# A change to a kernel

A Trainium2 kernel in Tile for eight cores. Each change is traced through the code before it is run; then its result is given, and at the end why.

## The inputs

From the reference program:

~~~python
D_MODEL = 2048
BATCH = 1
SEQ = 256
DEPTH = 2
SB_HEADS = 8
SB_HEAD_DIM = 128
SB_WIDTH = SB_HEADS * SB_HEAD_DIM
QUERY_BLOCK = 128
SSM_WIDTH = D_MODEL // 4
SSM_GROUP = 16
SSM_GROUPS = SSM_WIDTH // SSM_GROUP
SSM_STATE = 64
SCAN_CHUNK = 128
DT_MIN = 1e-3
DT_MAX = 1e-1
MEM_TOKENS = 256
MEM_HEADS = 4
MEM_HEAD_DIM = 128
MEM_WIDTH = MEM_HEADS * MEM_HEAD_DIM
N_BRANCHES = 3
IN_WIDTH = 3 * SB_WIDTH + SSM_WIDTH + MEM_WIDTH + N_BRANCHES * D_MODEL
D_FF = ((8 * D_MODEL + 3 * 256 - 1) // (3 * 256)) * 256
DN_ALPHA = (2 * DEPTH) ** 0.25
DN_BETA = (8 * DEPTH) ** -0.25
LN_EPS = 1e-5
kernel_name = "hybrid_sb_s5_mem_deepnorm"
~~~

The reference program's inputs, by name, type and shape, before any split over the cores:

~~~text
x: bfloat16 [1, 256, 2048]
mem: bfloat16 [1, 256, 2048]
w_in: bfloat16 [2, 2048, 10240]
b_in: bfloat16 [2, 10240]
sb_w_out: bfloat16 [2, 1024, 2048]
ssm_lambda_re: bfloat16 [2, 32, 64]
ssm_lambda_im: bfloat16 [2, 32, 64]
ssm_log_dt: bfloat16 [2, 32]
ssm_b_re: bfloat16 [2, 32, 64, 16]
ssm_b_im: bfloat16 [2, 32, 64, 16]
ssm_c_re: bfloat16 [2, 32, 16, 64]
ssm_c_im: bfloat16 [2, 32, 16, 64]
ssm_d: bfloat16 [2, 512]
ssm_w_glu: bfloat16 [2, 512, 1024]
ssm_w_out: bfloat16 [2, 512, 2048]
mem_w_kv: bfloat16 [2, 2048, 1024]
mem_w_out: bfloat16 [2, 512, 2048]
w_o: bfloat16 [2, 2048, 2048]
ln1_g: bfloat16 [2, 2048]
ln1_b: bfloat16 [2, 2048]
ffn_w_gate_up: bfloat16 [2, 2048, 11264]
ffn_w_down: bfloat16 [2, 5632, 2048]
ln2_g: bfloat16 [2, 2048]
ln2_b: bfloat16 [2, 2048]
~~~

## The kernel

This version passes the check below. Parts that the changes do not touch are left out, as marked.

~~~python
from contextlib import ExitStack
import concourse.bass as bass
import concourse.tile as tile
from concourse import mybir
BF = mybir.dt.bfloat16
F32 = mybir.dt.float32
I32 = mybir.dt.int32
AL = mybir.AluOpType
AF = mybir.ActivationFunctionType
X = mybir.AxisListType.X
ALL = ("core_a", "core_b", "hbm")
GROUPS = [list(range(8))]
D = 2048
ALPHA = 4.0 ** 0.25
EPS = 1e-5
FF = 5632
FFC = 704
TWO_PI = 6.2831845
INV_2PI = 0.15915494309189535
MAGIC = 12582912.0
SCALE = 128.0 ** -0.5
def input_shard_spec():
# ... lines 23 to 38 left out
def kernel(tc, ins, outs):
    nc = tc.nc
    V, S, PE, G, SP = nc.vector, nc.scalar, nc.tensor, nc.gpsimd, nc.sync
    out = outs[0][0]
    pid = nc.partition_id()
    head = pid % 4
    half = pid // 4
    with (
        nc.allow_non_contiguous_dma(reason="small parameter loads"),
        tc.sbuf_pool(name="const", bufs=1) as cp,
        tc.sbuf_pool(name="wts", bufs=1) as wp,
        tc.sbuf_pool(name="act", bufs=1) as ap,
        tc.sbuf_pool(name="tmp", bufs=2) as tp,
        tc.psum_pool(name="acc", bufs=6) as pacc,
        tc.psum_pool(name="ptr", bufs=2) as ptr,
    ):
        ctx = ExitStack()
        EN = mybir.EngineType
        ctx.enter_context(tc.manual_schedule(engines={EN.PE, EN.DVE, EN.Activation}))
        bulk = []
        DEPTH = 3
        def load1(dst, src):
            i = SP.dma_start(out=dst, in_=src)
            if len(bulk) >= DEPTH:
                tc.add_manual_dep(
                    i.ins, bulk[-DEPTH].ins.name,
                    mybir.DependencyInfo(mybir.DependencyClass.Sync, mybir.DependencyReason.DATA),
                    reason="few loads in flight",
                )
            bulk.append(i)
        def load(dst, src, step=None):
            n = dst.shape[1]
            step = step or n
            for k in range(0, n, step):
                load1(dst[:, k:k + step], src[:, k:k + step])
        RING = 32
        opened = []
        def exchange(dst, src, stream, **pattern):
            reads = "reduce" in pattern
            with tc.collective(replica_groups=GROUPS, shared_outs=[dst], shared_ins=[src] if reads else [],
                               sems=2 if opened else RING, stream=stream) as cc:
                opened.append(cc)
                inc = cc.remote_dma_broadcast_einops(dst, src, remote_sem=cc.sems[0], local_sem=cc.sems[1], **pattern)
                own = nc.gpsimd.remote_dma_broadcast_local_sem_inc
                if reads:
                    cc.wait_inc(cc.sems[1], own, acquire=[dst])
                    cc.wait_inc(cc.sems[0], inc, acquire_for_writing=[src])
                else:
                    cc.wait_inc(cc.sems[1], own, acquire_for_writing=[src])
                    cc.wait_inc(cc.sems[0], inc, acquire=[dst])
        def acc(name="acc"):
            return pacc.tile([128, 512], F32, name=name, tag="acc")
        xnat = ap.tile([128, 4, D], BF, name="xnat", tag="hbuf")
        boot = wp.tile([128, 2, 4096], BF, name="boot", tag="wdn")
        memT = boot[:, 0, :].rearrange("p (b c) -> p b c", b=16)
        for h in range(2):
            for n in range(0, D, 1024):
                load1(xnat[:, h, n:n + 1024], ins["x"][0, h * 128:h * 128 + 128, n:n + 1024])
        ident = cp.tile([128, 128], BF, name="ident")
        G.memset(ident[:], 1.0)
        G.affine_select(out=ident[:], in_=ident[:], pattern=[[-1, 128]], compare_op=AL.is_equal,
                        fill=0.0, base=0, channel_multiplier=1)
        mth = cp.tile([128, 128], F32, name="mth")
        G.memset(mth[:], 1.0)
        G.affine_select(out=mth[:], in_=mth[:], pattern=[[-1, 128]], compare_op=AL.is_gt,
                        fill=-1.0, base=0, channel_multiplier=1)
        jvi = cp.tile([128, 42], I32, name="jvi")
        G.iota(jvi[:, 0:9], pattern=[[1, 9]], base=0, channel_multiplier=0)
        G.iota(jvi[:, 9:42], pattern=[[1, 33]], base=-1, channel_multiplier=0)
        jv = cp.tile([128, 42], F32, name="jv")
        same = cp.tile([128, 16, 8], F32, name="same")
        G.memset(same[:], 1.0 / D)
        G.affine_select(out=same[:], in_=same[:], pattern=[[-8, 16], [0, 8]], compare_op=AL.is_ge,
                        fill=0.0, base=0, channel_multiplier=1)
        G.affine_select(out=same[:], in_=same[:], pattern=[[8, 16], [0, 8]], compare_op=AL.is_ge,
                        fill=0.0, base=7, channel_multiplier=-1)
        erow = cp.tile([1, 129], F32, name="erow")
        G.memset(erow[:, 0:128], 1.0)
        G.memset(erow[:, 128:129], 4.0 * EPS)
        nhalf = cp.tile([128, 1], F32, name="nhalf")
        V.memset(nhalf[:], -0.5)
        ones = cp.tile([128, 1], F32, name="ones")
        V.memset(ones[:], 1.0)
        warm = cp.tile([128, 1], F32, name="warm")
        S.activation(warm[:], ones[:], AF.Exp)
        W = [dict(), dict()]
        def win(l):
            return ins["w_in"][l].rearrange("(k p) e -> p k e", p=128)
        def load_u(l):
            t = W[l]["u"] = wp.tile([128, 16, 64], BF, name="wu", tag="wu")
            load(t[:], win(l)[:, :, bass.ds(pid * 64 + 3072, 64)])
        def load_qkv(l, which):
            if "qkv" not in W[l]:
                W[l]["qkv"] = wp.tile([128, 3, 16, 128], BF, name="wqkv", tag="wqkv")
            for t in which:
                load(W[l]["qkv"][:, t], win(l)[:, :, bass.ds(pid * 128 + 1024 * t, 128)], 8)
        def load_kv(l):
            t = W[l]["kv"] = wp.tile([128, 16, 128], BF, name="wkv", tag="wkv")
            load(t[:], ins["mem_w_kv"][l].rearrange("(p k) e -> p k e", k=16))
        def load_qm(l):
            t = W[l]["qm"] = wp.tile([128, 16, 128], BF, name="wqm", tag="wqm")
            load(t[:], win(l)[:, :, bass.ds(head * 128 + 3584, 128)], 8)
        def load_gate(l, b):
            t = W[l][f"g{b}"] = wp.tile([128, 16, 256], BF, name=f"wg{b}", tag=f"wg{b}")
            load(t[:], win(l)[:, :, bass.ds(pid * 256 + 4096 + 2048 * b, 256)], 4)
        def load_small(l):
            w = W[l]
            blk = ap.tile([128, 40, 256], BF, name="wsmall", tag="hbuf")
            w["glu"] = blk[0:64, 0:8, :]
            glu = ins["ssm_w_glu"][l].rearrange("(r p) e -> p r e", p=64)
            load(blk[0:64, 0:8, 0:128], glu[:, :, bass.ds(head * 128, 128)])
            load(blk[0:64, 0:8, 128:256], glu[:, :, bass.ds(head * 128 + 512, 128)])
            w["sb"] = blk[:, 8:16, :]
            load(w["sb"], ins["sb_w_out"][l].rearrange("(k p) e -> p k e", p=128), 4)
            w["mem"] = blk[:, 20:24, :]
            load(w["mem"], ins["mem_w_out"][l].rearrange("(k p) e -> p k e", p=128))
            w["ssm"] = blk[:, 16:20, :]
            load(w["ssm"], ins["ssm_w_out"][l].rearrange("(k p) e -> p k e", p=128))
            w["o"] = blk[:, 24:40, :].rearrange("p (j n) e -> p j (n e)", j=2)
            for j in range(2):
                for n in range(0, D, 1024):
                    load1(w["o"][:, j, n:n + 1024], ins["w_o"][l][j * 128:j * 128 + 128, n:n + 1024])
        def load_gu(l, blocks, parts=(0, 1)):
            src = ins["ffn_w_gate_up"][l].rearrange("(k p) e -> p k e", p=128)
            for b in blocks:
                if b < 2:
                    for i in parts:
                        n = ("gate", "up")[i]
                        t = W[l][f"{n}{b}"] = wp.tile([128, 16, 256], BF, name=f"w{n}{b}", tag=("wga", "wg")[b] + str(i))
                        load(t[:], src[:, :, bass.ds(pid * FFC + FF * i + 256 * b, 256)], 4)
                else:
                    t = W[l]["gu2"] = wp.tile([128, 16, 384], BF, name="wgu2", tag="wqkv")
                    for i in range(2):
                        load(t[:, :, 192 * i:192 * i + 192], src[:, :, bass.ds(pid * FFC + FF * i + 512, 192)], 4)
        def load_down(l):
            t = W[l]["down"] = wp.tile([128, 6, D], BF, name="wdown", tag="wdn")
            src = ins["ffn_w_down"][l]
            for i in range(5):
                for n in range(0, D, 1024):
                    load1(t[:, i, n:n + 1024], src[i * 128:i * 128 + 128, n:n + 1024])
            load1(t[0:64, 5, :], src[640:704, :])
        P = [dict(), dict()]
        srow = cp.tile([4, 2 * 128 + 2], BF, name="srow")
        brow = boot[0:4, 1, :].rearrange("p (i c) -> p i c", i=2)
        cn = cp.tile([64, 2, 2, 2, 64], BF, name="cn")
        prow = boot[32:34, 1, 0:1536].rearrange("l (r p) -> l r p", r=12)
        col = cp.tile([128, 24], F32, name="col")
        lnp = cp.tile([128, 4, 2, 256], BF, name="lnp")
        LN = ("ln1_g", "ln2_g", "ln1_b", "ln2_b")
# ... lines 188 to 195 left out
        def load_params():
# ... lines 197 to 202 left out
            G.dma_start(out=prow[:, 11, 0:64], in_=ins["ssm_d"][:, :])
        def load_ln():
            for i, n in enumerate(LN):
                for l in range(2):
                    src = ins[n][l].rearrange("(c f) -> c f", c=8).unsqueeze(0).to_broadcast([16, 8, 256])
                    G.dma_start(out=lnp[:, i, l, :], in_=src)
                    P[l][n] = lnp[:, i, l]
        def load_xr():
            for h in range(2):
                xa[h] = ap.tile([128, 256], BF, name="xr", tag=f"xa{h}")
                src = ins["x"][0, bass.ds(pid * 16 + 128 * h, 16), :].rearrange("t (c f) -> (t c) f", c=8)
                G.dma_start(out=xa[h][:], in_=src)
        def prep_params():
            t = ptr.tile([128, 1024], BF, name="prt", tag="tr")
            for r in range(12):
                n = 64 if r in (0, 11) else 128
                PE.transpose(t[0:n, 2 * r:2 * r + 2], prow[:, r, 0:n], ident[32:34, 32:34])
            S.copy(col[0:64, :], t[0:64, 0:24])
            S.copy(col[64:128, 2:22], t[64:128, 2:22])
            G.tensor_scalar(col[:, 10:22], col[:, 10:22], 0.5, None, AL.mult)
            c = lambda r, l, n=128: col[0:n, 2 * r + l:2 * r + l + 1]
            for l in range(2):
                P[l].update(b_u=c(0, l, 64), b_q=c(1, l), b_k=c(2, l), b_v=c(3, l), b_qm=c(4, l), d=c(11, l, 64),
                            b_g=[[c(5 + 2 * b + j, l) for j in range(2)] for b in range(3)])
        pw = cp.tile([128, 3, 4, 9], F32, name="pw")
        cs = cp.tile([128, 2, 4, 42], F32, name="cs")
        sinS = cp.tile([128, 2, 4, 33], F32, name="sinS")
        bb = cp.tile([128, 2, 4, 16], F32, name="bb")
        mg = cp.tile([128, 4, 9], F32, name="mg")
        shared = {"pf": "mt2", "turns": "mt0", "tag": "me0", "tbg": "me1", "tav": "apt0", "tbv": "apt1",
                  "bd": "mt1"}
        f = lambda nm, shape, dt=F32: tp.tile(shape, dt, name=f"sp_{nm}", tag=shared.get(nm, f"sp_{nm}"), bufs=1)
        tables = {}
        def table_tiles(l, E):
            sw = tp.tile([128, 2, 2, 8, 64], BF, name="sw", tag="part", bufs=1)
            bd = f("bd", [128, 2, 2, 2, 64], BF)
            ck = cp.tile([128, 2, 2, 9, 64], BF, name="ck", tag="s_ck")
            decay = cp.tile([128, 2, 2, 17], F32, name="decay", tag="s_decay")
            tables[l] = sw, bd, ck, decay
            for t in (sw, ck, bd, decay):
                E.memset(t[:], 0.0)
        def prep_scalars():
            drow = f("drow", [4, 2, 64], BF)
            V.tensor_copy(drow[:], srow[:, 256:258].unsqueeze(2).to_broadcast([4, 2, 64]))
            t = ptr.tile([128, 1024], BF, name="srt", tag="tr")
# ... lines 248 to 266 left out
            def wrap(x):
                n = tp.tile([128, 4, 42], F32, name="sp_wr", tag="ath0", bufs=1)
                n = n[:, :, 0:x.shape[2]]
                V.tensor_scalar(n, x, MAGIC, None, AL.add)
                V.tensor_scalar(n, n, MAGIC, None, AL.subtract)
                V.tensor_sub(x, x, n)
# ... lines 273 to 315 left out
        def prep_tables(l):
            p = P[l]
            L = slice(2 * l, 2 * l + 2)
# ... lines 319 to 322 left out
            p["decay"] = decay
            def cplx(E, nm, dst, n, xr, xi, ar_, ai_, op):
                ta, tb = f("ta" + nm, [128, 2, 9, 16]), f("tb" + nm, [128, 2, 9, 16])
                E.tensor_tensor(ta[:, :, 0:n], xr, ar_, AL.mult)
                E.tensor_tensor(tb[:, :, 0:n], xi, ai_, AL.mult)
                for g in range(2):
                    for q in range(2):
                        c0 = (2 * q + g) * 16
                        E.tensor_tensor(dst[g * 64:g * 64 + 64, q, :, c0:c0 + 16],
                                        ta[g * 64:g * 64 + 64, q, 0:n], tb[g * 64:g * 64 + 64, q, 0:n], op)
            pk = lambda i, n: pw[:, i, L, 0:n].unsqueeze(3).to_broadcast([128, 2, n, 16])
            ex = lambda a, n: a.unsqueeze(2).to_broadcast([128, 2, n, 16])
            br_, bi_ = ex(bb[:, 0, L], 8), ex(bb[:, 1, L], 8)
            cplx(G, "g", sw[:, :, 0], 8, br_, bi_, pk(0, 8), pk(1, 8), AL.subtract)
            cplx(G, "g", sw[:, :, 1], 8, br_, bi_, pk(1, 8), pk(0, 8), AL.add)
            if l == 0:
                V.tensor_copy(cn[:, :, :, 1, :], cn[:, :, :, 0, :])
            cc_ = f("cc", [128, 2, 2, 16])
            for r in range(2):
                ct = ptr.tile([128, 1024], BF, name="ct", tag="tr")
                PE.transpose(ct[:, 0:64], cn[:, r, l].rearrange("a d p -> a (d p)"), ident[0:64, 0:64])
                cv = ct[:, 0:64].rearrange("n (q g c) -> n q g c", q=2, g=2)
                for g in range(2):
# ... lines 346 to 358 left out
            wt = cp.tile([128, 16, 128], BF, name="wt", tag="s_wt")
            for hh in range(2):
                tps = ptr.tile([128, 1024], BF, name="wtp", tag="tr")
                for i in range(8):
                    n = hh * 8 + i
                    q, r, kk = n // 8, (n // 4) % 2, n % 4
                    PE.transpose(tps[:, i * 128:(i + 1) * 128],
                                 sw[:, q, r, 2 * kk:2 * kk + 2, :].rearrange("n a c -> n (a c)"), ident[:])
                S.copy(wt[:, hh * 8:hh * 8 + 8, :].rearrange("a b c -> a (b c)"), tps[:])
            p["wt"] = wt
            kps = acc("kps")
            n = 0
            for q in range(2):
# ... lines 372 to 375 left out
            kp = cp.tile([128, 4, 64], BF, name="kp", tag="s_kp")
            kv_ = kps[:].rearrange("n (kk b c) -> n kk b c", kk=4, b=2)
            V.tensor_copy(kp[0:64], kv_[0:64, :, 0, :])
            V.tensor_copy(kp[64:128], kv_[64:128, :, 1, :])
            p["kp"] = kp
        def XT(xT, k):
            return xT[:, :, (k % 2) * 8 + k // 2, :]
        def transpose_x(h):
            xT = ap.tile([128, 8, 16, 16], BF, name=f"xT{h}", tag=f"xT{h}", bufs=2)
            for j, copy in enumerate((S.copy if h else V.tensor_copy, S.copy)):
                t = ptr.tile([128, 1024], BF, name="xt", tag="tr")
                for c in range(8):
                    k = 2 * c + j
                    PE.transpose(t[:, c * 128:(c + 1) * 128], xnat[:, h, k * 128:(k + 1) * 128], ident[:])
                copy(xT[:, :, j * 8:j * 8 + 8, :].rearrange("p r c t -> p c r t"),
                     t[:].rearrange("p (c r t) -> p c r t", c=8, r=8))
            return xT
        def transpose_mem(h):
            for b, copy in enumerate((S.copy, S.copy)):
                t = ptr.tile([128, 1024], BF, name="xt", tag="tr")
                for i in range(8):
                    PE.transpose(t[:, i * 128:(i + 1) * 128], xnat[:, 2 + h, b * 8 + i::16], ident[:])
                copy(memT[:, b * 8:b * 8 + 8, h * 128:(h + 1) * 128], t[:].rearrange("p (a c) -> p a c", a=8))
        xa = [None, None]
        class MemKV:
            def __init__(s, l):
                s.l = l
            def mm(s):
                ps = acc("kvps")
                for k in range(16):
                    PE.matmul(ps[:, 0:256], W[s.l]["kv"][:, k, :], memT[:, k, :], start=k == 0, stop=k == 15)
                mine = ap.tile([128, 256], BF, name="kvm", tag="lxo")
                S.copy(mine[:], ps[:, 0:256])
                s.every = ap.tile([128, 8, 256], BF, name="kva", tag="recv")
                exchange(s.every[:], mine[:], "kv", repeat="R p f -> S p R f")
            def sel(s):
                l = s.l
                sel = ap.tile([128, 2, 256], BF, name="kvs", tag="kvs")
                V.tensor_copy(sel[:, 0:1, :], s.every[:, bass.ds(head, 1), :])
                V.tensor_copy(sel[:, 1:2, :], s.every[:, bass.ds(head + 4, 1), :])
                km = cp.tile([128, 256], BF, name=f"km{l}")
                G.tensor_copy(km[:], sel[:, 0, :])
                vm = cp.tile([128, 2, 128], BF, name=f"vm{l}")
                t = ptr.tile([128, 1024], BF, name="vmt", tag="tr")
                for b in range(2):
                    PE.transpose(t[:, b * 128:(b + 1) * 128], sel[:, 1, b * 128:(b + 1) * 128], ident[:])
                S.copy(vm[:].rearrange("p a b -> p (a b)"), t[:, 0:256])
                P[l]["km"], P[l]["vm"] = km, vm
        class Layer:
            def __init__(s, l):
                s.l, s.w, s.p = l, W[l], P[l]
                s.kT = ap.tile([128, 256], BF, name="kT", tag="kT")
                s.vn = ap.tile([128, 2, 128], BF, name="vn", tag="vn")
                s.last = None
        class Mix:
            def __init__(s, L, h, xT):
                s.L, s.l, s.h, s.xT, s.p, s.w = L, L.l, h, xT, L.p, L.w
                s.out = ap.tile([128, 256], BF, name="mixo", tag=f"mixo{h}")
                s.gt = ap.tile([128, 3, 2, 128], BF, name="gt", tag=f"gt{h}")
            def t(s, nm, shape, dt=F32):
                return tp.tile(shape, dt, name=nm, tag=nm, bufs=1)
            def th(s, nm, shape, dt=F32):
                return tp.tile(shape, dt, name=nm, tag=f"{nm}{s.h}", bufs=1)
            def u(s):
                s.u2 = u2 = tp.tile([128, 128], BF, name="u2", tag=f"u2{s.h}", bufs=1)
                ups = acc("ups")
                for k in range(16):
                    PE.matmul(ups[0:64, 0:128], s.w["u"][:, k, :], XT(s.xT, k), start=k == 0, stop=k == 15)
                S.activation(u2[0:64, :], ups[0:64, 0:128], AF.Identity, bias=s.p["b_u"])
                S.activation(u2[64:128, 1:128], ups[0:64, 0:127], AF.Identity, bias=s.p["b_u"])
                V.memset(u2[64:128, 0:128:8], 0.0)
            def sps(s):
                u2, p, h = s.u2, s.p, s.h
                sps = acc("sps")
                for q in range(2):
                    for r in range(2):
                        for kk in range(4):
                            c0 = (r * 2 + q) * 16
                            PE.matmul(sps[:, c0:c0 + 16], p["wt"][:, (q * 2 + r) * 4 + kk, :], u2[:, 7 - 2 * kk::8],
                                      start=kk == 0, stop=kk == 3)
                rot = lambda a, i: a[:, :, 16 * h + i:16 * h + i + 16]
                cosb = lambda i: rot(p["cos"], i).unsqueeze(1).to_broadcast([128, 2, 2, 16])
                sin = lambda r, i: rot(p["sinS"][:, r], i)
                m1, m2 = s.t("ss_m1", [128, 2, 2, 17]), s.t("ss_m2", [128, 2, 2, 16])
                sx = s.t("ss_sx", [128, 2, 2, 16])
                gt = tp.tile([128, 2, 2, 17], F32, name="ss_g", tag="ss_g", bufs=2)
                S.copy(sx[:].rearrange("n r q j -> n (r q j)"), sps[:, 0:64])
                if h == 0:
                    V.memset(m1[:, :, :, 0:1], 0.0)
                else:
                    V.tensor_copy(m1[:, :, :, 0:1], s.L.last[:, :, :, 16:17])
                V.tensor_tensor(m1[:, :, :, 1:17], sx[:], cosb(1), AL.mult)
                for r in range(2):
                    V.tensor_mul(m2[:, r], sx[:, 1 - r], sin(r, 1))
                V.tensor_add(m1[:, :, :, 1:17], m1[:, :, :, 1:17], m2[:])
                fl = lambda t: t[:].rearrange("n r q j -> n (r q j)")
                V.tensor_tensor_scan(fl(gt), fl(p["decay"]), fl(m1), 0.0, AL.mult, AL.add)
                s.L.last = gt
                V.tensor_tensor(sx[:], gt[:, :, :, 0:16], cosb(0), AL.mult)
                for r in range(2):
                    V.tensor_mul(m2[:, r], gt[:, 1 - r, :, 0:16], sin(r, 0))
                s.hp = s.th("ss_hp", [128, 2, 2, 16], BF)
                V.tensor_sub(s.hp[:], sx[:], m2[:])
            def yps(s):
                u2, p, hp = s.u2, s.p, s.hp
                yps = acc("yps")
                yv = yps[0:64, 0:128].rearrange("n (j t) -> n j t", t=8)
                uv = u2[:].rearrange("n (j t) -> n j t", t=8)
                for kk in range(4):
                    k = 2 * kk
                    PE.matmul(yv[:, :, k:8], p["kp"][:, kk, :], uv[:, :, 0:8 - k], start=kk == 0, stop=False)
                for t in range(8):
                    for q in range(2):
                        for r in range(2):
                            PE.matmul(yv[:, :, t], p["ck"][:, q, r, t + 1, :], hp[:, r, q, :], start=False,
                                      stop=t == 7 and q == 1 and r == 1)
                y, th = (s.th(f"gl_{n}", [64, 128]) for n in ("y", "th"))
                y2 = s.t("gl_y2", [64, 128])
                V.scalar_tensor_tensor(y[:], u2[0:64, :], p["d"], yps[0:64, 0:128], AL.mult, AL.add)
                V.tensor_mul(y2[:], y[:], y[:])
                V.tensor_scalar(y2[:], y2[:], 0.044715, 1.0, AL.mult, AL.add)
                V.tensor_mul(y2[:], y2[:], y[:])
                S.activation(th[:], y2[:], AF.Tanh, scale=0.7978845608028654)
                s.y, s.gth = y, th
            def gelu(s):
                y, th = s.y, s.gth
                gm = ap.tile([64, 128], BF, name="gm", tag=f"gm{s.h}")
                V.scalar_tensor_tensor(gm[:], th[:], 1.0, y[:], AL.add, AL.mult)
                s.ga = ap.tile([64, 8, 128], BF, name="ga", tag=f"ga{s.h}")
                exchange(s.ga[:], gm[:], f"g{s.h}", repeat="R p f -> S p R f")
            def glu(s):
                w = s.w["glu"]
                gs = s.t("gs", [64, 8, 64], BF)
                V.tensor_copy(gs[:], s.ga[:, :, bass.ds(half * 64, 64)])
                pa, pb = acc("gpa"), acc("gpb")
                for dst, c0 in ((pb, 128), (pa, 0)):
                    for r in range(8):
                        PE.matmul(dst[:, 0:64], w[:, r, c0:c0 + 128], gs[:, r, :], start=r == 0, stop=r == 7)
                th = s.t("gth", [128, 64])
                S.activation(th[:], pb[:, 0:64], AF.Tanh, scale=0.25)
                V.scalar_tensor_tensor(s.out[:, 192:256], th[:], 1.0, pa[:, 0:64], AL.add, AL.mult)
            def send(s):
                s.all = ap.tile([128, 8, 256], BF, name="sg", tag=f"sg{s.h}")
                exchange(s.all[:], s.out[:], f"s{s.h}", repeat="R p f -> S p R f")
            def proj(s, t):
                ps = acc("qk")
                for k in range(16):
                    PE.matmul(ps[:, 0:128], s.w["qkv"][:, t, k, :], XT(s.xT, k), start=k == 0, stop=k == 15)
                return ps[:, 0:128]
            def k(s):
                S.activation(s.L.kT[:, s.h * 128:(s.h + 1) * 128], s.proj(1), AF.Identity, bias=s.p["b_k"])
            def q(s):
                s.qT = s.th("qT", [128, 128], BF)
                S.activation(s.qT[:], s.proj(0), AF.Identity, bias=s.p["b_q"])
            def v(s):
                s.vT = s.th("vT", [128, 128], BF)
                S.activation(s.vT[:], s.proj(2), AF.Identity, bias=s.p["b_v"])
            def vt(s):
                t = ptr.tile([128, 1024], BF, name="vt", tag="tr")
                PE.transpose(t[:, 0:128], s.vT[:], ident[:])
                S.copy(s.L.vn[:, s.h, :], t[:, 0:128])
            def zmm(s):
                n = 128 * (s.h + 1)
                zp = acc("zp")
                PE.matmul(zp[:, 0:n], s.qT[:], s.L.kT[:, 0:n], start=True, stop=True)
                s.a = a = s.th("ath", [128, 256])
                S.activation(a[:, 0:n], zp[:, 0:n], AF.Tanh, scale=0.5 * SCALE)
            def zd(s):
                n = 128 * (s.h + 1)
                a, pt = s.a, s.th("apt", [128, 258])
                V.tensor_tensor(a[:, n - 128:n], a[:, n - 128:n], mth[:], AL.min)
                V.tensor_scalar(a[:, 0:n], a[:, 0:n], -0.5, 0.5, AL.mult, AL.add)
                V.memset(pt[:, n:n + 1], 1.0)
                V.tensor_tensor_scan(pt[:, 0:n][:, ::-1], a[:, 0:n][:, ::-1], ones[:].to_broadcast([128, n]), 1.0,
                                     AL.mult, AL.mult)
                s.wb = tp.tile([128, 256], BF, name="awb", tag=f"awb{s.h}", bufs=1)
                V.tensor_sub(s.wb[:, 0:n], pt[:, 1:n + 1], pt[:, 0:n])
            def awt(s):
                n = 128 * (s.h + 1)
                t = ptr.tile([128, 1024], BF, name="awt", tag="tr")
                for b in range(s.h + 1):
                    PE.transpose(t[:, b * 128:(b + 1) * 128], s.wb[:, b * 128:(b + 1) * 128], ident[:])
                s.wT = tp.tile([128, 256], BF, name="awT", tag=f"awT{s.h}", bufs=1)
                S.copy(s.wT[:, 0:n], t[:, 0:n])
            def sbp(s):
                ps = acc("sbp")
                for b in range(s.h + 1):
                    PE.matmul(ps[:, 0:128], s.L.vn[:, b, :], s.wT[:, b * 128:(b + 1) * 128], start=b == 0, stop=b == s.h)
                V.tensor_copy(s.out[:, 0:128], ps[:, 0:128])
            def xs(s):
                s.xsel = s.t("xs", [128, 4, 16, 16], BF)
                V.tensor_copy(s.xsel[:], s.xT[:, bass.ds(half * 4, 4), :, :])
            def qm(s):
                ps = acc("qmp")
                for k in range(16):
                    PE.matmul(ps[:, 0:64], s.w["qm"][:, k, :], XT(s.xsel, k), start=k == 0, stop=k == 15)
                s.qmT = s.th("qm", [128, 64], BF)
                S.activation(s.qmT[:], ps[:, 0:64], AF.Identity, bias=s.p["b_qm"])
            def smp(s):
                sp = acc("smp")
                PE.matmul(sp[0:64, 0:256], s.qmT[:], s.p["km"][:], start=True, stop=True)
                s.mx = mx = tp.tile([64, 4], F32, name="mx", tag="mx")
                V.reduce_max(mx[:, 0:1], sp[0:64, 0:256], axis=X)
                V.tensor_scalar(mx[:, 1:2], mx[:, 0:1], -SCALE, None, AL.mult)
                s.e = e = s.th("me", [64, 256])
                S.activation(e[:], sp[0:64, 0:256], AF.Exp, bias=mx[:, 1:2], scale=SCALE, accum_out=mx[:, 2:3])
            def soft(s):
                mx, e = s.mx, s.e
                V.reciprocal(mx[:, 3:4], mx[:, 2:3])
                s.pb = s.th("mpb", [64, 256], BF)
                V.tensor_scalar(s.pb[:], e[:], mx[:, 3:4], None, AL.mult)
            def mpt(s):
                t = ptr.tile([128, 1024], BF, name="mpt", tag="tr")
                for b in range(2):
                    PE.transpose(t[:, b * 64:(b + 1) * 64], s.pb[:, b * 128:(b + 1) * 128], ident[0:64, 0:64])
                s.pT = s.th("mpT", [128, 2, 64], BF)
                S.copy(s.pT[:].rearrange("p b t -> p (b t)"), t[:, 0:128])
            def mmp(s):
                ps = acc("mmp")
                for b in range(2):
                    PE.matmul(ps[:, 0:64], s.p["vm"][:, b, :], s.pT[:, b, :], start=b == 0, stop=b == 1)
                V.tensor_copy(s.out[:, 128:192], ps[:, 0:64])
            def g(s, b, js=(0, 1)):
                for j in js:
                    ps = acc("gps")
                    for k in range(16):
                        PE.matmul(ps[:, 0:128], s.w[f"g{b}"][:, k, j * 128:(j + 1) * 128], XT(s.xT, k),
                                  start=k == 0, stop=k == 15)
                    S.activation(s.gt[:, b, j, :], ps[:, 0:128], AF.Tanh, scale=0.5, bias=s.p["b_g"][b][j])
            def br(s, j):
                w, all_ = s.w, s.all
                if j == 0:
                    s.mm = ap.tile([128, 2, 128], BF, name="mrg", tag=f"mrg{s.h}")
                    s.bp = [None, None]
                ps = s.bp[j] = [acc(f"br{b}") for b in range(3)]
                for b, wt, kn, rhs in (
                    (0, w["sb"], 8, lambda k: all_[:, k, 0:128]),
                    (2, w["mem"], 4, lambda k: all_[:, k::4, 128:192]),
                    (1, w["ssm"], 4, lambda k: all_[:, k::4, 192:256]),
                ):
                    for k in range(kn):
                        PE.matmul(ps[b][:, 0:128], wt[:, k, j * 128:(j + 1) * 128], rhs(k),
                                  start=k == 0, stop=k == kn - 1)
            def gated(s, j):
                ps, m = s.bp[j], [s.t(f"mt{b}", [128, 2, 128]) for b in range(3)] if j == 0 else s.bm
                s.bm = m
                for b in (0, 2, 1):
                    V.scalar_tensor_tensor(m[b][:, j], s.gt[:, b, j], 1.0, ps[b][:, 0:128], AL.add, AL.mult)
                V.tensor_add(m[0][:, j], m[0][:, j], m[2][:, j])
                V.scalar_tensor_tensor(s.mm[:, j], m[1][:, j], 0.25, m[0][:, j], AL.mult, AL.add)
            def wo(s):
                return Norm(s.L, 1, s.h).sums(
                    [lambda n, j=j: (s.mm[:, j, :], s.w["o"][:, j, n]) for j in range(2)], ((0, 1, 2), (3,)))
        class Norm:
            def __init__(s, L, which, h):
                s.L, s.l, s.n, s.h, s.p = L, L.l, which, h, L.p
                s.xo = None
                s.scatter = L.l == 0 or which == 1
            def sums(s, terms, runs):
                part = tp.tile([128, D], BF, name="part", tag="part", bufs=1)
                for run in runs:
                    ps = {n: acc("pp") for n in run}
                    for i, term in enumerate(terms):
                        for n in run:
                            a, b = term(slice(n * 512, n * 512 + 512))
                            PE.matmul(ps[n][:], a, b, start=i == 0, stop=i == len(terms) - 1)
                    for n in run:
                        (S.copy, V.tensor_copy)[n % 2](part[:, n * 512:n * 512 + 512], ps[n][:])
                if s.scatter:
                    s.recv = ap.tile([128, 256], BF, name="rsum", tag="rsum")
                    exchange(s.recv[:], part[:], f"p{s.h}", reduce="R (S t) (c f) -> S (t c) f", op=AL.add, sizes={"c": 8})
                else:
                    s.recv = ap.tile([128, 8, 256], BF, name="recv", tag="recv")
                    exchange(s.recv[:], part[:], f"p{s.h}", rearrange="R (S t) (c f) -> S (t c) R f", sizes={"c": 8})
                return s
            def reduce(s):
                h = s.h
                y = s.y = tp.tile([128, 256], F32, name="ly", tag=f"ly{h}", bufs=1)
                z = s.z = tp.tile([128, 256], F32, name="lz", tag=f"lz{h}", bufs=1)
                st = s.st = tp.tile([128, 2], F32, name="lst", tag=f"lst{h}", bufs=1)
                total = s.recv
                if not s.scatter:
                    total = acc("tot")
                    for r in range(8):
                        PE.matmul(total[:, 0:256], ident[:], s.recv[:, r, :], start=r == 0, stop=r == 7)
                V.scalar_tensor_tensor(y[:], xa[h][:], 2.0 * ALPHA, total[:, 0:256], AL.mult, AL.add, accum_out=st[:, 0:1])
                S.activation(z[:], y[:], AF.Square, accum_out=st[:, 1:2])
            def stats(s):
                h, st = s.h, s.st
                ps = acc("lps")
                PE.matmul(ps[:, 0:2], same[:].rearrange("p t c -> p (t c)"), st[:], start=True, stop=False)
                PE.matmul(ps[:, 1:2], erow[:, 0:128], erow[:, 128:129], start=False, stop=True)
                m = s.m = tp.tile([128, 4], F32, name="lm", tag=f"lm{h}", bufs=1)
                V.tensor_scalar(m[:, 0:1], ps[:, 0:1], -1.0, None, AL.mult)
                V.scalar_tensor_tensor(m[:, 1:2], m[:, 0:1], ps[:, 0:1], ps[:, 1:2], AL.mult, AL.add)
                G.tensor_tensor(m[:, 3:4], m[:, 1:2], nhalf[:], AL.pow)
            def apply(s):
                m, h, z = s.m, s.h, s.z
                if s.xo is not None:
                    return s.xo
                V.tensor_scalar(z[:], s.y[:], m[:, 0:1], m[:, 3:4], AL.add, AL.mult)
                V.tensor_mul(z[:], z[:], s.p[f"ln{s.n}_g"])
                xo = ap.tile([128, 256], BF, name="lxo", tag="lxo")
                V.tensor_add(xo[:], z[:], s.p[f"ln{s.n}_b"])
                s.xo = xo
                return xo
            def spread(s):
                xo, h = s.apply(), s.h
                t = ptr.tile([128, 1024], BF, name="lt", tag="tr")
                for j in range(2):
                    PE.transpose(t[:, j * 128:(j + 1) * 128], xo[:, j * 128:(j + 1) * 128], ident[:])
                xs = ap.tile([128, 256], BF, name="lxs", tag="lxs")
                V.tensor_copy(xs[:].rearrange("p (j c t) -> p j c t", j=2, c=8),
                              t[:, 0:256].rearrange("p (j t c) -> p j c t", j=2, t=16))
                xT = ap.tile([128, 8, 16, 16], BF, name=f"xT{h}", tag=f"xT{h}", bufs=2)
                exchange(xT[:].rearrange("p r k t -> p r (k t)"), xs[:], f"x{h}", repeat="R p f -> S p R f")
                na = ap.tile([128, 256], F32, name="xa", tag=f"xa{h}", bufs=1)
                G.tensor_tensor(na[:], s.z[:], s.p[f"ln{s.n}_b"], AL.add)
                xa[h] = na
                return xT
            def final(s):
                xo, h = s.apply(), s.h
                xf = ap.tile([128, D], BF, name=f"xf{h}", tag=f"xT{h}", bufs=2)
                exchange(xf[:], xo[:], f"x{h}", repeat="R (t c) f -> S (R t) (c f)", sizes={"c": 8})
                for n, q in enumerate((SP, S)):
                    q.dma_start(out=out[h * 128 + n * 64:h * 128 + n * 64 + 64, :], in_=xf[n * 64:n * 64 + 64, :])
        class Ffn:
            def __init__(s, L, h, xT):
                s.L, s.l, s.w, s.h, s.xT = L, L.l, L.w, h, xT
                s.hm = ap.tile([128, 6, 128], BF, name="hm", tag="hm")
            def mm(s, ps, c, w, col):
                for k in range(16):
                    PE.matmul(ps[:, c:c + 128], w[:, k, col:col + 128], XT(s.xT, k), start=k == 0, stop=k == 15)
            def silu(s, pg):
                p, n = pg.shape
                t = tp.tile([128, 256], F32, name="fth", tag="fth")
                th = t[0:p, 0:n]
                S.activation(th, pg, AF.Tanh, scale=0.5)
                V.scalar_tensor_tensor(th, th, 1.0, pg, AL.add, AL.mult)
                return th
            def gate(s, b):
                pg = acc("fg")
                for i in range(2):
                    s.mm(pg, i * 128, s.w[f"gate{b}"], i * 128)
                s.th = s.silu(pg[:, 0:256])
            def up(s, b):
                pu = acc("fu")
                for i in range(2):
                    s.mm(pu, i * 128, s.w[f"up{b}"], i * 128)
                V.tensor_mul(s.hm[:, 2 * b:2 * b + 2, :].rearrange("p a b -> p (a b)"), s.th, pu[:, 0:256])
                s.order = getattr(s, "order", []) + [2 * b, 2 * b + 1]
            def tail(s):
                w = s.w["gu2"]
                px, pyz = acc("fx"), acc("fyz")
                s.mm(px, 0, w, 0)
                s.mm(pyz, 0, w, 128)
                tx = s.silu(px[:, 0:128])
                s.mm(pyz, 128, w, 256)
                u4 = tp.tile([128, 128], F32, name="fu4", tag="fu4", bufs=1)
                u5 = tp.tile([64, 128], F32, name="fu5", tag="fu5", bufs=1)
                S.copy(u4[0:64, :], pyz[64:128, 0:128])
                S.copy(u4[64:128, :], pyz[0:64, 128:256])
                V.tensor_mul(s.hm[:, 4, :], tx, u4[:])
                S.copy(u5[:], pyz[64:128, 128:256])
                V.tensor_mul(s.hm[0:64, 5, :], s.silu(pyz[0:64, 0:128]), u5[:])
                s.order = getattr(s, "order", []) + [4, 5]
            def down(s):
                rows = lambda i: 128 if i < 5 else 64
                return Norm(s.L, 2, s.h).sums(
                    [lambda c, i=i, n=rows(i): (s.hm[0:n, i, :], s.w["down"][0:n, i, c]) for i in s.order], ((0, 1), (2, 3)))
        load_ssm_params()
        load_params()
        table_tiles(0, V)
        V.tensor_copy(jv[:], jvi[:])
        load_xr()
        load_ln()
        load_u(0)
        for h in range(2):
            for n in range(0, D, 1024):
                load1(xnat[:, 2 + h, n:n + 1024], ins["mem"][0, h * 128:h * 128 + 128, n:n + 1024])
        load_kv(0)
        load_qkv(0, (1, 0))
        load_gate(0, 0)
        load_qkv(0, (2,))
        load_qm(0)
        load_gate(0, 1)
        load_gate(0, 2)
        xT = [transpose_x(0)]
        sc = prep_scalars()
        next(sc)
        xT.append(transpose_x(1))
        next(sc)
        prep_params()
        for _ in sc:
            pass
        L = Layer(0)
        a, b = [Mix(L, h, xT[h]) for h in range(2)]
        a.u()
        b.u()
        pt = prep_tables(0)
        next(pt)
        transpose_mem(0)
        next(pt)
        transpose_mem(1)
        load_small(0)
        next(pt)
        kv = MemKV(0)
        kv.mm()
        load_kv(1)
        load_gu(0, (0, 2))
        a.k()
        b.k()
        a.q()
        b.q()
        for _ in pt:
            pass
        a.zmm()
        b.zmm()
        a.sps()
        b.sps()
        a.g(0)
        a.zd()
        a.yps()
        b.zd()
        b.g(0, (0,))
        a.gelu()
        b.yps()
        a.v()
        b.gelu()
        b.v()
        a.vt()
        a.xs()
        b.g(0, (1,))
        b.vt()
        a.awt()
        a.qm()
        b.awt()
        b.xs()
        a.sbp()
        b.qm()
        b.sbp()
        kv.sel()
        a.g(1, (0,))
        a.smp()
        b.smp()
        a.g(1, (1,))
        a.soft()
        a.glu()
        b.soft()
        a.mpt()
        b.mpt()
        b.glu()
        a.mmp()
        a.send()
        b.mmp()
        b.send()
        a.g(2)
        kv = MemKV(1)
        kv.mm()
        load_gu(0, (1,), (0,))
        load_down(0)
        load_gu(0, (1,), (1,))
        load_u(1)
        load_qm(1)
        a.br(0)
        a.br(1)
        a.gated(0)
        a.gated(1)
        n0 = a.wo()
        b.g(1)
        b.g(2)
        load_gate(1, 2)
        n0.reduce()
        n0.stats()
        b.br(0)
        n0.apply()
        b.br(1)
        b.gated(0)
        x0 = n0.spread()
        b.gated(1)
        n1 = b.wo()
        for l in range(2):
            if l == 0:
                load_small(1)
            A = Ffn(L, 0, x0)
            A.gate(0)
            A.up(0)
            A.tail()
            if l == 0:
                kv.sel()
            n1.reduce()
            A.gate(1)
            n1.stats()
            n1.apply()
            A.up(1)
            x1 = n1.spread()
            n0 = A.down()
            B = Ffn(L, 1, x1)
            if l == 0:
# ... lines 875 to 878 left out
            if l == 0:
                load_qkv(1, (1, 0, 2))
                next(pt)
            B.gate(1)
            if l == 0:
                next(pt)
            B.up(1)
            n0.reduce()
            if l == 0:
                load_gate(1, 0)
                load_gate(1, 1)
            B.gate(0)
            n0.stats()
            n0.apply()
            if l == 0:
                for _ in pt:
                    pass
            B.up(0)
            if l == 0:
                xT0 = n0.spread()
                load_gu(1, (0,))
            else:
                n0.final()
            n1 = B.down()
            if l == 1:
                n1.reduce()
                n1.stats()
                n1.final()
                break
            load_down(1)
            L = Layer(1)
            a = Mix(L, 0, xT0)
            a.xs()
            a.u()
            a.k()
# ... lines 914 to 916 left out
            a.v()
            a.qm()
            a.g(2, (0,))
            n1.reduce()
            a.zd()
            a.g(2, (1,))
            n1.stats()
            n1.apply()
            a.yps()
            a.smp()
            a.g(0, (0,))
            a.gelu()
            a.vt()
            a.g(0, (1,))
            a.soft()
            b = Mix(L, 1, n1.spread())
            a.awt()
            a.g(1, (0,))
            a.sbp()
            a.mpt()
            a.g(1, (1,))
            a.mmp()
            a.glu()
            a.send()
            b.xs()
            b.u()
            b.k()
# ... lines 944 to 949 left out
            a.gated(1)
            b.yps()
            n0 = a.wo()
            b.v()
            b.gelu()
# ... lines 955 to 983 left out
~~~

## The check

Each version is built for the chip and then run in the instruction-level simulator with its race detector on. The run must end, and the outputs must be finite and agree with the reference within bounds. A version can fail by a data race, a semaphore race, a deadlock, NaN or inf, wrong values, a read of memory that it has not written, or a refusal by the build. The simulator fills memory that was never written with NaN and refuses most reads of bytes that still belong to an earlier tile. Tile gives a tile its slot at its first write; tiles of one tag take their slots in the order in which the code first writes them, while other ready work may be reordered; a deadlock over slots is found when the kernel is built.

## Change 1, to the kernel above

~~~diff
--- before.py
+++ after.py
@@ -74,26 +74,19 @@
         RING = 32
         opened = []
         def exchange(dst, src, stream, **pattern):
-            reads = "reduce" in pattern
-            with tc.collective(replica_groups=GROUPS, shared_outs=[dst], shared_ins=[src] if reads else [],
-                               sems=2 if opened else RING, stream=stream) as cc:
+            with tc.collective(replica_groups=GROUPS, shared_outs=[dst], sems=2 if opened else RING, stream=stream) as cc:
                 opened.append(cc)
                 inc = cc.remote_dma_broadcast_einops(dst, src, remote_sem=cc.sems[0], local_sem=cc.sems[1], **pattern)
-                own = nc.gpsimd.remote_dma_broadcast_local_sem_inc
-                if reads:
-                    cc.wait_inc(cc.sems[1], own, acquire=[dst])
-                    cc.wait_inc(cc.sems[0], inc, acquire_for_writing=[src])
-                else:
-                    cc.wait_inc(cc.sems[1], own, acquire_for_writing=[src])
-                    cc.wait_inc(cc.sems[0], inc, acquire=[dst])
+                cc.wait_inc(cc.sems[1], nc.gpsimd.remote_dma_broadcast_local_sem_inc, acquire_for_writing=[src])
+                cc.wait_inc(cc.sems[0], inc, acquire=[dst])
         def acc(name="acc"):
             return pacc.tile([128, 512], F32, name=name, tag="acc")
-        xnat = ap.tile([128, 4, D], BF, name="xnat", tag="hbuf")
         boot = wp.tile([128, 2, 4096], BF, name="boot", tag="wdn")
-        memT = boot[:, 0, :].rearrange("p (b c) -> p b c", b=16)
+        memT = boot[:, 0, :].rearrange("p (r k t) -> p r k t", r=8, k=16)
+        own = ap.tile([64, D], BF, name="own", tag="hbuf")
         for h in range(2):
-            for n in range(0, D, 1024):
-                load1(xnat[:, h, n:n + 1024], ins["x"][0, h * 128:h * 128 + 128, n:n + 1024])
+            load1(own[h * 16:h * 16 + 16, :], ins["x"][0, bass.ds(pid * 16 + 128 * h, 16), :])
+        load1(own[32:64, :], ins["mem"][0, bass.ds(pid * 32, 32), :])
         ident = cp.tile([128, 128], BF, name="ident")
         G.memset(ident[:], 1.0)
         G.affine_select(out=ident[:], in_=ident[:], pattern=[[-1, 128]], compare_op=AL.is_equal,
@@ -380,22 +373,24 @@
             p["kp"] = kp
         def XT(xT, k):
             return xT[:, :, (k % 2) * 8 + k // 2, :]
-        def transpose_x(h):
-            xT = ap.tile([128, 8, 16, 16], BF, name=f"xT{h}", tag=f"xT{h}", bufs=2)
-            for j, copy in enumerate((S.copy if h else V.tensor_copy, S.copy)):
-                t = ptr.tile([128, 1024], BF, name="xt", tag="tr")
-                for c in range(8):
-                    k = 2 * c + j
-                    PE.transpose(t[:, c * 128:(c + 1) * 128], xnat[:, h, k * 128:(k + 1) * 128], ident[:])
-                copy(xT[:, :, j * 8:j * 8 + 8, :].rearrange("p r c t -> p c r t"),
-                     t[:].rearrange("p (c r t) -> p c r t", c=8, r=8))
+        def gather_inputs():
+            t = ptr.tile([128, 1024], BF, name="xt", tag="tr")
+            for i in range(16):
+                k = 2 * (i % 8) + i // 8
+                PE.transpose(t[:, i * 32:i * 32 + 32], own[0:32, k * 128:k * 128 + 128], ident[0:32, 0:32])
+            for k in range(16):
+                PE.transpose(t[:, 512 + k * 32:544 + k * 32], own[32:64, k::16], ident[32:64, 32:64])
+            xT = []
+            for h, copy, tag in ((0, V.tensor_copy, "lxs"), (1, S.copy, "lxo")):
+                xs = ap.tile([128, 256], BF, name="xs", tag=tag)
+                copy(xs[:].rearrange("p (k t) -> p k t", k=16),
+                     t[:, 0:512].rearrange("p (k h t) -> p h k t", k=16, h=2)[:, h])
+                xT.append(ap.tile([128, 8, 16, 16], BF, name=f"xT{h}", tag=f"xT{h}", bufs=2))
+                exchange(xT[h][:].rearrange("p r k t -> p r (k t)"), xs[:], f"x{h}", repeat="R p f -> S p R f")
+            ms = ap.tile([128, 512], BF, name="ms", tag="hm")
+            S.copy(ms[:], t[:, 512:1024])
+            exchange(memT.rearrange("p r k t -> p r (k t)"), ms[:], "kv", repeat="R p f -> S p R f")
             return xT
-        def transpose_mem(h):
-            for b, copy in enumerate((S.copy, S.copy)):
-                t = ptr.tile([128, 1024], BF, name="xt", tag="tr")
-                for i in range(8):
-                    PE.transpose(t[:, i * 128:(i + 1) * 128], xnat[:, 2 + h, b * 8 + i::16], ident[:])
-                copy(memT[:, b * 8:b * 8 + 8, h * 128:(h + 1) * 128], t[:].rearrange("p (a c) -> p a c", a=8))
         xa = [None, None]
         class MemKV:
             def __init__(s, l):
@@ -403,10 +398,10 @@
             def mm(s):
                 ps = acc("kvps")
                 for k in range(16):
-                    PE.matmul(ps[:, 0:256], W[s.l]["kv"][:, k, :], memT[:, k, :], start=k == 0, stop=k == 15)
+                    PE.matmul(ps[:, 0:256], W[s.l]["kv"][:, k, :], memT[:, :, k, :], start=k == 0, stop=k == 15)
                 mine = ap.tile([128, 256], BF, name="kvm", tag="lxo")
                 S.copy(mine[:], ps[:, 0:256])
-                s.every = ap.tile([128, 8, 256], BF, name="kva", tag="recv")
+                s.every = ap.tile([128, 8, 256], BF, name="kva", tag=("recv", "xT0")[s.l], bufs=s.l + 1)
                 exchange(s.every[:], mine[:], "kv", repeat="R p f -> S p R f")
             def sel(s):
                 l = s.l
@@ -630,7 +625,6 @@
             def __init__(s, L, which, h):
                 s.L, s.l, s.n, s.h, s.p = L, L.l, which, h, L.p
                 s.xo = None
-                s.scatter = L.l == 0 or which == 1
             def sums(s, terms, runs):
                 part = tp.tile([128, D], BF, name="part", tag="part", bufs=1)
                 for run in runs:
@@ -641,23 +635,17 @@
                             PE.matmul(ps[n][:], a, b, start=i == 0, stop=i == len(terms) - 1)
                     for n in run:
                         (S.copy, V.tensor_copy)[n % 2](part[:, n * 512:n * 512 + 512], ps[n][:])
-                if s.scatter:
-                    s.recv = ap.tile([128, 256], BF, name="rsum", tag="rsum")
-                    exchange(s.recv[:], part[:], f"p{s.h}", reduce="R (S t) (c f) -> S (t c) f", op=AL.add, sizes={"c": 8})
-                else:
-                    s.recv = ap.tile([128, 8, 256], BF, name="recv", tag="recv")
-                    exchange(s.recv[:], part[:], f"p{s.h}", rearrange="R (S t) (c f) -> S (t c) R f", sizes={"c": 8})
+                s.recv = ap.tile([128, 8, 256], BF, name="recv", tag="recv")
+                exchange(s.recv[:], part[:], f"p{s.h}", rearrange="R (S t) (c f) -> S (t c) R f", sizes={"c": 8})
                 return s
             def reduce(s):
                 h = s.h
                 y = s.y = tp.tile([128, 256], F32, name="ly", tag=f"ly{h}", bufs=1)
                 z = s.z = tp.tile([128, 256], F32, name="lz", tag=f"lz{h}", bufs=1)
                 st = s.st = tp.tile([128, 2], F32, name="lst", tag=f"lst{h}", bufs=1)
-                total = s.recv
-                if not s.scatter:
-                    total = acc("tot")
-                    for r in range(8):
-                        PE.matmul(total[:, 0:256], ident[:], s.recv[:, r, :], start=r == 0, stop=r == 7)
+                total = acc("tot")
+                for r in range(8):
+                    PE.matmul(total[:, 0:256], ident[:], s.recv[:, r, :], start=r == 0, stop=r == 7)
                 V.scalar_tensor_tensor(y[:], xa[h][:], 2.0 * ALPHA, total[:, 0:256], AL.mult, AL.add, accum_out=st[:, 0:1])
                 S.activation(z[:], y[:], AF.Square, accum_out=st[:, 1:2])
             def stats(s):
@@ -749,10 +737,10 @@
         V.tensor_copy(jv[:], jvi[:])
         load_xr()
         load_ln()
+        V.tensor_copy(jv[:], jvi[:])
+        load_xr()
+        load_ln()
         load_u(0)
-        for h in range(2):
-            for n in range(0, D, 1024):
-                load1(xnat[:, 2 + h, n:n + 1024], ins["mem"][0, h * 128:h * 128 + 128, n:n + 1024])
         load_kv(0)
         load_qkv(0, (1, 0))
         load_gate(0, 0)
@@ -760,24 +748,21 @@
         load_qm(0)
         load_gate(0, 1)
         load_gate(0, 2)
-        xT = [transpose_x(0)]
+        xT = gather_inputs()
         sc = prep_scalars()
         next(sc)
-        xT.append(transpose_x(1))
         next(sc)
         prep_params()
         for _ in sc:
             pass
+        load_small(0)
         L = Layer(0)
         a, b = [Mix(L, h, xT[h]) for h in range(2)]
         a.u()
         b.u()
         pt = prep_tables(0)
         next(pt)
-        transpose_mem(0)
         next(pt)
-        transpose_mem(1)
-        load_small(0)
         next(pt)
         kv = MemKV(0)
         kv.mm()
@@ -792,46 +777,44 @@
         a.zmm()
         b.zmm()
         a.sps()
+        a.v()
         b.sps()
-        a.g(0)
+        b.v()
+        a.g(0, (0,))
+        a.xs()
+        a.yps()
+        a.vt()
+        a.qm()
+        b.xs()
+        b.vt()
+        a.gelu()
+        b.qm()
+        b.yps()
         a.zd()
-        a.yps()
+        kv.sel()
+        a.g(0, (1,))
+        b.gelu()
+        a.awt()
+        a.smp()
         b.zd()
-        b.g(0, (0,))
-        a.gelu()
-        b.yps()
-        a.v()
-        b.gelu()
-        b.v()
-        a.vt()
-        a.xs()
-        b.g(0, (1,))
-        b.vt()
-        a.awt()
-        a.qm()
+        b.smp()
+        a.sbp()
+        a.soft()
         b.awt()
-        b.xs()
-        a.sbp()
-        b.qm()
-        b.sbp()
-        kv.sel()
-        a.g(1, (0,))
-        a.smp()
-        b.smp()
-        a.g(1, (1,))
-        a.soft()
-        a.glu()
         b.soft()
         a.mpt()
+        b.sbp()
+        a.g(1, (0,))
         b.mpt()
+        a.mmp()
+        b.mmp()
+        a.glu()
+        a.send()
+        a.g(1, (1,))
         b.glu()
-        a.mmp()
-        a.send()
-        b.mmp()
         b.send()
         a.g(2)
-        kv = MemKV(1)
-        kv.mm()
+        b.g(0, (0,))
         load_gu(0, (1,), (0,))
         load_down(0)
         load_gu(0, (1,), (1,))
@@ -842,11 +825,15 @@
         a.gated(0)
         a.gated(1)
         n0 = a.wo()
+        b.g(0, (1,))
         b.g(1)
-        b.g(2)
+        kv = MemKV(1)
+        kv.mm()
+        n0.reduce()
+        b.g(2, (0,))
+        n0.stats()
+        b.g(2, (1,))
         load_gate(1, 2)
-        n0.reduce()
-        n0.stats()
         b.br(0)
         n0.apply()
         b.br(1)
@@ -882,23 +869,23 @@
             B.gate(1)
             if l == 0:
                 next(pt)
+            n0.reduce()
             B.up(1)
-            n0.reduce()
+            n0.stats()
             if l == 0:
                 load_gate(1, 0)
                 load_gate(1, 1)
+            n0.apply()
             B.gate(0)
-            n0.stats()
-            n0.apply()
             if l == 0:
                 for _ in pt:
                     pass
-            B.up(0)
             if l == 0:
                 xT0 = n0.spread()
                 load_gu(1, (0,))
             else:
                 n0.final()
+            B.up(0)
             n1 = B.down()
             if l == 1:
                 n1.reduce()
~~~

### Trace

1. Hunks in the diff's order.
 - `exchange`: drops `shared_ins` and the reduce-only waits. It keeps one wait on `cc.sems[1]` (frees src) and one on `cc.sems[0]` (acquires dst).
 - `xnat` (tag hbuf, four row blocks) becomes `own` [64, D] in hbuf: x rows at partitions 0:16 and 16:32, mem rows at 32:64. `memT` becomes an (r k t) view of `boot[:, 0]`.
 - `transpose_x` and `transpose_mem` become `gather_inputs`: one `ptr` tile, 32 transposes, three copies (tags lxs, lxo, hm) and three exchanges (x0, x1, kv).
 - `MemKV`: rhs is `memT[:, :, k, :]`; `kva` takes tag recv (l=0) or xT0 with bufs=2 (l=1).
 - `Norm`: the scatter form goes; every norm uses `recv` [128,8,256] and eight identity matmuls.
 - Main: `jv` copy, `load_xr` and `load_ln` run twice; mem loads go; `load_small(0)` moves earlier; layer-0 steps are reordered; `MemKV(1).mm` moves after `load_down(0)`; `n0` steps in the FFN move.

2. Exchange. With `"reduce"` gone from `sums`, is any reducing caller left? The printed callers pass `repeat` or `rearrange` only. For those, the old else branch had the same two waits, and `shared_ins` was an empty list. Each caller keeps its completion wait on `inc` before dst is read, so this hunk closes.

3. Layout of x. Slot i in `t` holds k = 2*(i%8)+i//8. For i=0 k=0; i=1 k=2; i=8 k=1; i=15 k=15. `XT` reads slot (k%2)*8+k//2: k=2 gives 1, k=1 gives 8, k=15 gives 15. The 32 columns of a slot are h*16+t, and the copy splits them as `(k h t) -> p h k t`, taking `[:, h]`. Sender r places tokens r*16+t+128h, so the (r, t) order gives 128 tokens in order. The values match.

4. Layout of mem. `own[32:64, k::16]` yields features 16p+k, matching the weight's `(p k) e`. Columns 512+32k to 544+32k fill 512..1023, and core r's 32 tokens go to `memT[:, r, k, :]`. 8*16*32 = 4096 elements, the size of `boot[:, 0]`. The rhs [128,8,32] has 256 columns. Values match here too.

5. Operands of the new transposes. The x group uses `own[0:32, ...]` with `ident[0:32, 0:32]`; the mem group uses `own[32:64, ...]` with `ident[32:64, 32:64]`. Contraction is 32 rows, starting at partition 0 and at partition 32, both legal starts. Each output is [128, 32] bf16, an even unit-step run starting on a 4-byte boundary, so paired writes land properly. `t` is 1024 bf16 = 2048 bytes, exactly one PSUM bank.

6. Which row tiles write that bank? The x group occupies PE rows 0..31 (row tile 0), the mem group rows 32..63 (row tile 32). Trip i=0 writes `t[:, 0:32]`, i=15 writes `t[:, 480:512]`; the next PE instruction, k=0 of the second loop, writes `t[:, 512:544]`, and k=15 writes `t[:, 992:1024]`. All 128 output partitions are written, so all four quadrants of one bank see both row tiles.

7. Does anything order trip i=15 before k=0 of the next loop? Manual scheduling gives PE queue order. A wait for the mem load may stand before k=0, but that concerns a DMA, not the completion of the prior transpose. No copy separates the loops: the first reader of `t` follows both. The Trainium skill's PSUM page states that different row tiles cannot access the same bank at once, that software must synchronise them, and that two such writes of one tiling mode into a bank and quadrant raise the collision, even though columns differ. Its tensor engine page says that matmuls of different row groups run concurrently, starting about 4 ns apart, so the queue alone does not keep them apart. Tile adds only queue order between two TensorE instructions, which is insufficient precisely across row tiles. The accesses therefore stay unordered within one bank.

8. Is this shape already present in unchanged code? `prep_params` transposes rows 32:34 only, into its own `prt` tile. `stats` mixes 128 rows with one row, and `down` 128 with 64, all starting at partition 0; neither pairs row tiles 0 and 32 of one mode. The new code is the first printed place to do so. Part of `prep_scalars` and `prep_tables` is left out and cannot be compared.

9. Copies from `t`: DVE reads `[:, h]` for h=0, ACT for h=1 and for `ms`. ACT and DVE share the bank, but Tile serialises two engines within one bank, so these accesses are ordered.

10. Does the doubled setup block hang? The second `load_xr` makes a new tile on `xa{h}` with bufs=1; the first has only its load as accessor, so it releases when that lands. `lnp` is rewritten with equal bytes. Wasteful only.

11. `boot` and `wdown` share `wdn`. `load_down(0)` is now coded before `MemKV(1).mm` reads `memT`. The release of `boot` depends on those matmuls, so the load waits for them. Can PE reach them? Before them come `a.br`, `a.wo`, `b.g(0,(1,))` and `b.g(1)`; their weights come from loads coded before `load_down`, and `load_kv(1)` also precedes it. `load_gu(0,(1,),(0,))` on wg0 waits for `b.g(0,(1,))`, which needs no later load. There is no cycle.

12. `recv`, one slot: kva(0), read by `kv.sel()`; then `a.wo`, read by `n0.reduce()` before `b.wo`; then `n1.reduce()` before `A.down`; then `n0.reduce()` before `B.down`. Each reader precedes the next writer. The layer-1 tail is left out partly. `xT0`, two slots: gathered xT0, kva(1), x0 (after all `a` reads), layer-1 xT0 (after `kv.sel()` in the loop). This order drains.

13. `lxo`: xs, kvm(0), kvm(1), then `lxo` of n0, each freed by its exchange. `hm` holds 1024 bytes of `ms` in a 1536-byte slot. `own` leaves hbuf after the transposes, before `load_small` writes. No space grows.

14. Reordered Mix calls: `kv.sel` precedes both `smp`; `sbp`, `mmp` and `glu` precede each `send`; all gates precede `gated`; `a.qm` precedes `b.xs` on the single xs slot. Every value has its producer before it.

15. Weighing. Layout, slots and waits close. The remaining fault is the pair of row tiles in the one `xt` bank, met almost at the start of the run and ahead of any output. The expected failure is a PSUM bank conflict between unordered TensorE writes; the doubt is whether the detector treats queue order on one engine as sufficient.

Verdict before the run: it fails with a data race (chance of passing: 32 in 100).

### Result

The version failed with a data race.

~~~text
concourse.bass_interp.WorkerRaceCondition: Worker process crashed during simulation: 2 (exit code 1), 3 (exit code 1), 4 (exit code 1), 5 (exit code 1), 6 (exit code 1), 7 (exit code 1), 8 (exit code 1)
Worker 2 raised bass_rust.PsumBankConflict: PSUM bank conflict (core 1): PE WRITE(xt_235) and the earlier PE WRITE(xt_235) both use PSUM bank 6, partitions 0-31, and nothing orders them: the earlier instruction is PE instruction #32 and engine PE is only synchronized with PE instructions through #0. PSUM collision: two Tensor Engine matmuls from different row tiles (stationary operands at SBUF partitions 0 and 32, tiling mode 32x128) write the same PSUM bank quadrant (partitions 0-127 and 0-127) without ordering. The PE array runs different row tiles of one tiling mode concurrently; on trn2 th [cut]
Prior Instruction I-251 :  PE Matmult out=[dt.bfloat16@xt_235_set+480:[[1024, 128], [1, 32]]] in=[dt.bfloat16@ident_126_set:[[128, 32], [1, 32]], dt.bfloat16@own_122_set+1920:[[2048, 32], [1, 128]]] start_tensor_calc=True stop_tensor_calc=True is_transpose=True tile_size=(32, 128) tile_position=(0, 0) ldweights=False  layer=timed_kernel
Current Instruction I-252 :  PE Matmult out=[dt.bfloat16@xt_235_set+512:[[1024, 128], [1, 32]]] in=[dt.bfloat16@ident_126_set+4128:[[128, 32], [1, 32]], dt.bfloat16@own_122_set+65536:[[2048, 32], [16, 128]]] start_tensor_calc=True stop_tensor_calc=True is_transpose=True tile_size=(32, 128) tile_position=(32, 0) ldweights=False  layer=timed_kernel
Prior Instruction Traceback:
File "kernel.py", line 751, in kernel
xT = gather_inputs()
File "kernel.py", line 380, in gather_inputs
PE.transpose(t[:, i * 32:i * 32 + 32], own[0:32, k * 128:k * 128 + 128], ident[0:32, 0:32])
~~~

## Trying a fix

Steps 6 and 7 found it: I-251 is i=15 from `own[0:32]` (column 480, row tile 0), I-252 is k=0 from `own[32:64]` (column 512, row tile 32), both in `xt_235`, bank 6. The mem group needs its own PSUM tile; `ptr` already has two banks.

~~~diff
--- before.py
+++ after.py
@@ -379,6 +379,7 @@
                 k = 2 * (i % 8) + i // 8
                 PE.transpose(t[:, i * 32:i * 32 + 32], own[0:32, k * 128:k * 128 + 128], ident[0:32, 0:32])
+            mt = ptr.tile([128, 1024], BF, name="mt", tag="tr")
             for k in range(16):
-                PE.transpose(t[:, 512 + k * 32:544 + k * 32], own[32:64, k::16], ident[32:64, 32:64])
+                PE.transpose(mt[:, k * 32:k * 32 + 32], own[32:64, k::16], ident[32:64, 32:64])
             xT = []
             for h, copy, tag in ((0, V.tensor_copy, "lxs"), (1, S.copy, "lxo")):
@@ -389,5 +390,5 @@
                 exchange(xT[h][:].rearrange("p r k t -> p r (k t)"), xs[:], f"x{h}", repeat="R p f -> S p R f")
             ms = ap.tile([128, 512], BF, name="ms", tag="hm")
-            S.copy(ms[:], t[:, 512:1024])
+            S.copy(ms[:], mt[:, 0:512])
             exchange(memT.rearrange("p r k t -> p r (k t)"), ms[:], "kv", repeat="R p f -> S p R f")
             return xT
~~~

Row tile 0 now writes only `t` and row tile 32 only `mt`, two live tiles in different banks. The copies free `t` and `mt` for the later `tr` tiles, and `ptr` already has both slots, so no PSUM space is added and no cycle appears. The mem columns move to 0:512 with the same layout. What remains is a fault behind the early stop, in the three new exchanges, the reordered loads or the unprinted tail; the trace found none there. Chance of passing: 77 in 100.

The patched version passed the check.

The pass confirms that a separate `ptr` tile for the mem transposes removes the conflict, and that the exchanges and reordered steps behind it hold in the simulator; the patched version was not run on a chip. This cures the fault. `t` and `mt` hold both `tr` slots, so `srt` in `prep_scalars` waits for the copies out of `t`. No other printed place needs mending.

## Why change 1 failed

The rule that decides the case is in the message and in the Trainium skill's PSUM page: different row tiles of one tiling mode may not write one bank and quadrant at once, and software must order them. Before the change, `transpose_x` and `transpose_mem` read all 128 partitions of `xnat` in every transpose, so no two row tiles met in an `xt` tile.

A chip is likely to be affected as well: the skill reports measured collisions of this kind, giving error 1004 or silently wrong sums. Those measurements name matmuls; these transposes were not run on a chip.

The trace in hindsight. Steps 5 to 7 decided the case and hold. The result settles the closing doubt: queue order on PE does not satisfy the detector across row tiles of one tiling mode that write the same PSUM bank and quadrant. One detail of step 13 is false: the `lxo` tile of `n0` in layer 0 is not freed by an exchange but by the transposes in `spread`, whose copy in `lxs` is what the exchange sends. The order of that tag still holds. That steps 10 to 13 hold no deadlock over slots was settled when the failing version was built; its run ended too early to settle the rest of steps 10 to 14, and the patched version, which keeps those lines, bears that out for the simulator. Step 8 could not compare `prep_scalars` and `prep_tables`, partly left out, and step 12 left part of the layer-1 tail open.

To carry over. When transposes or matmuls from different row tiles of one tiling mode write the same PSUM bank and the same 32-partition quadrants of it, check that something other than PE queue order separates them, or give each row tile its own bank; disjoint columns do not help.
